# A change to a kernel

A Trainium2 kernel in Tile. Each change is traced through the code before it is run; then its result is given, and at the end why.

## The inputs

From the reference program:

~~~python
D_MODEL = 1024
BATCH = 1
SEQ = 1024
DEPTH = 1
DEC_BATCH = 8
DEC_SEQ = 1
PAST_LEN = 4096
PAGE_SIZE = 128
EXPAND = 2
D_MIX = EXPAND * D_MODEL
C_A = 3 * D_MIX // 8
HD_A = 64
H_A = C_A // HD_A
PATTERNS = ((128, 1), (512, 4), (2048, 16))
MAX_WINDOW = 2048
DIL_BLOCK = 128
C_B = D_MIX // 4
G_B = 8
SGU_CHUNK = 128
C_C = D_MIX - C_A - C_B
K_C = 128
H_C = C_C // K_C
V_C = C_C // H_C
HG_CHUNK = 16
SPLITS = (C_A,) * 4 + (C_B,) * 3 + (C_C,) * 4
N_IN = sum(SPLITS)
EPS = 1e-6
F32 = jnp.float32
kernel_name = 'hybrid_dilated_sgu_hgrn2_step'
_first_inputs = setup_inputs
_narrow_inputs = setup_inputs
_drawn_inputs = setup_inputs
def setup_inputs(seed: int = 0) -> dict:
    key = jax.random.key(seed)
    ks = jax.random.split(key, 18)
    nrm = jax.random.normal
    wbuf = min(MAX_WINDOW, PAST_LEN)
    return {
        'x_prompt': nrm(ks[0], (BATCH, SEQ, D_MODEL), F32),
        'x_sample': nrm(ks[1], (DEC_BATCH, DEC_SEQ, D_MODEL), F32),
        'cache_k': nrm(ks[2], (DEPTH, DEC_BATCH, wbuf, H_A, HD_A), F32),
        'cache_v': nrm(ks[3], (DEPTH, DEC_BATCH, wbuf, H_A, HD_A), F32),
        'state_hgrn': 0.5 * nrm(ks[4], (DEPTH, DEC_BATCH, H_C, K_C, V_C), F32),
        'norm_g': 1.0 + 0.02 * nrm(ks[5], (DEPTH, D_MODEL), F32),
        'w_in': nrm(ks[6], (DEPTH, D_MODEL, N_IN), F32) * D_MODEL ** -0.5,
        'q_norm_g': 1.0 + 0.02 * nrm(ks[7], (DEPTH, C_A), F32),
        'k_norm_g': 1.0 + 0.02 * nrm(ks[8], (DEPTH, C_A), F32),
        'sgu_ln_g': 1.0 + 0.02 * nrm(ks[9], (DEPTH, C_B), F32),
        'sgu_ln_b': 0.02 * nrm(ks[10], (DEPTH, C_B), F32),
        'sgu_w': nrm(ks[11], (DEPTH, G_B, SGU_CHUNK, SGU_CHUNK), F32) * SGU_CHUNK ** -0.5,
        'sgu_b': 0.02 * nrm(ks[12], (DEPTH, G_B, SGU_CHUNK), F32),
        'hgrn_lb_logits': 0.5 * nrm(ks[13], (DEPTH, C_C), F32),
        'hgrn_norm_g': 1.0 + 0.02 * nrm(ks[14], (DEPTH, C_C), F32),
        'w_out': nrm(ks[15], (DEPTH, D_MIX, D_MODEL), F32) * D_MIX ** -0.5,
    }
def setup_inputs(seed=0):
    import zlib
    import numpy as np
    out = dict(_first_inputs(seed))
    spreads = {}
    factors = {}
    for name, (base, spread) in spreads.items():
        noise = np.random.default_rng([zlib.crc32(name.encode()), seed]).standard_normal(out[name].shape)
        drawn = base * np.exp(spread * noise) if base else spread * noise
        out[name] = jnp.asarray(drawn.astype(out[name].dtype))
    for name, factor in factors.items():
        out[name] = (out[name] * factor).astype(out[name].dtype)
    return out
def setup_inputs(seed=0):
    out = dict(_narrow_inputs(seed))
    wider = {'q_norm_g': 12.0,
     'k_norm_g': 3.28,
     'sgu_ln_g': 3.24,
     'sgu_ln_b': 3.06,
     'sgu_b': 11.83,
     'hgrn_norm_g': 8.73}
    for name, times in wider.items():
        mean = out[name].mean()
        out[name] = (mean + times * (out[name] - mean)).astype(out[name].dtype)
    return out
def setup_inputs(seed=0):
    import zlib
    import numpy as np
    out = dict(_drawn_inputs(seed))
    spreads = {}
    factors = {'q_norm_g': 5.29}
    for name, (base, spread) in spreads.items():
        noise = np.random.default_rng([zlib.crc32(name.encode()), seed]).standard_normal(out[name].shape)
        drawn = base * np.exp(spread * noise) if base else spread * noise
        out[name] = jnp.asarray(drawn.astype(out[name].dtype))
    for name, factor in factors.items():
        out[name] = (out[name] * factor).astype(out[name].dtype)
    return out
~~~

## The kernel

This version passes the check below. Parts that the changes do not touch are left out, as marked.

~~~python
from contextlib import ExitStack
import numpy as np
import concourse.bass as bass
import concourse.tile as tile
from concourse import mybir
F32 = mybir.dt.float32
F32R = mybir.dt.float32r
BF16 = mybir.dt.bfloat16
U8 = mybir.dt.uint8
AF = mybir.ActivationFunctionType
ALU = mybir.AluOpType
AX = mybir.AxisListType
PSUM = bass.MemoryType.PSUM
DRAM = bass.MemoryType.DRAM
P = 128
D = 1024
KD = D // P
S = 1024
NT = S // P
NS = 8
L = S + NS
TC = L // 3
NW = 256
HA = 12
E = 64
CB = 512
HC = 6
EPS = 1e-6
WB = 2048
OFF_Q, OFF_K, OFF_V, OFF_AZ = 0, 768, 1536, 2304
OFF_BU, OFF_BV, OFF_BZ = 3072, 3584, 4096
OFF_CQ, OFF_CF, OFF_CI, OFF_CZ = 4608, 5376, 6144, 6912
# ... lines 33 to 39 stand in the diff
    c += ((d >= 0) & (d <= 512) & (d % 4 == 0))
    c += ((d >= 0) & (d <= 2048) & (d % 16 == 0))
    return c.astype(np.float32)
def shape_constants():
    i = np.arange(P)
    o = np.arange(NT)
    c = {}
    c["ident"] = np.eye(P, dtype=np.float32)
    c["cmask"] = _count(P * o[None, :, None] + i[None, None, :] - i[:, None, None])
    cq = _count(P * (NT - 1 - o)[None, :, None] + i[:, None, None] - i[None, None, :])
    c["nmask"] = np.where(cq > 0, 0.0, NEG).astype(np.float32)
    lm = np.zeros((P, len(LEVELS), 64), np.float32)
    for li, h in enumerate(LEVELS):
        t = (2 * h * np.arange(64 // h)[:, None] + h + np.arange(h)[None, :]).reshape(-1)
# ... lines 54 to 68 stand in the diff
    dbg = dbg or {}
    x_p = ins["x_prompt"][0]
    x_s = ins["x_sample"].rearrange("b o d -> (b o) d")
    w_in = ins["w_in"][0].rearrange("(k p) n -> p k n", p=P)
    def mm(out, lhsT, rhs, start, stop):
        nc.tensor.matmul(out, lhsT=lhsT, rhs=rhs, start=start, stop=stop)
    with tc.tile_pool(name="const", bufs=1) as cp, tc.tile_pool(name="sb", bufs=1) as sb, \
            tc.tile_pool(name="ps", bufs=1, space=PSUM) as pm:
        def wk(nm, shape=(P, L), dt=F32):
            return sb.tile(list(shape), dt, tag="wk", name=nm, bufs=N_WK)
        def inp(nm, shape=(P, L), dt=F32):
            return sb.tile(list(shape), dt, tag="in", name=nm, bufs=N_IN_SLOTS)
        def s2(nm, dt=F32, shape=(P, 512)):
# ... lines 82 to 87 stand in the diff
            return pm.tile([P, n], F32, tag=tag, name=nm, bufs=bufs)
        def p_proj(nm):
            return psum("proj", nm, 2)
        def p_tr(nm):
            return psum("tr", nm, 1)
        def p_st(nm):
# ... lines 94 to 101 stand in the diff
        table(EXPLN)
        def rstd(out, ss, scale, tmp):
            n = out.shape[0]
            nc.vector.tensor_scalar(tmp, ss, scale, EPS, ALU.mult, ALU.add)
            nc.scalar.activation(out, tmp, AF.Ln)
            nc.scalar.activation(out, out, AF.Exp, scale=-0.5)
            nc.vector.tensor_tensor(tmp, tmp, out, ALU.mult)
            nc.vector.tensor_tensor(tmp, tmp, out, ALU.mult)
            nc.vector.tensor_scalar(tmp, tmp, -0.5, 1.5, ALU.mult, ALU.add)
            nc.vector.tensor_tensor(out, out, tmp, ALU.mult)
        ident = cp.tile([P, P], F32, name="ident")
        nc.scalar.dma_start(ident, ins["ident"])
        ones = cp.tile([P, P], F32, name="ones")
# ... lines 115 to 119 left out
        ysT = cp.tile([P, 2 * KD, NS], F32, name="ysT")
        y_d = tc.dram_tile([2 * D, S], F32, name="y_scr")
        qkv_d = tc.dram_tile([3, NS, HA * E], F32, name="qkv_scr")
        last_dma = [None]
        def load_w(cols, nm):
            blk = []
            for i in range(KD // 2):
                raw = sb.tile([P, 2, NW], F32, tag="wraw", name=f"wr_{nm}_{i}", bufs=2)
                hi = sb.tile([P, 2, NW], F32R, tag="whi", name=f"wh_{nm}_{i}", bufs=6)
# ... lines 129 to 174 left out
        def proj_nat_s(blk, nm):
# ... lines 176 to 183 left out
            dst = small(f"sd_{nm}", NW, NS, tag="sdst")
# ... lines 185 to 196 left out
        cmask, nmask = (masks[:, i].rearrange("p a b -> p (a b)") for i in range(2))
        nc.gpsimd.dma_start(masks[:, 0], ins["cmask"])
        nc.gpsimd.dma_start(masks[:, 1], ins["nmask"])
        qkg = cp.tile([P, 2, 6], F32, name="qkg")
        nc.scalar.dma_start(qkg[:, 0, :], ins["q_norm_g"][0].rearrange("(a p) -> p a", p=P))
        nc.scalar.dma_start(qkg[:, 1, :], ins["k_norm_g"][0].rearrange("(a p) -> p a", p=P))
# ... lines 203 to 216 stand in the diff
                rstd(ss[:, 8:16], ss[:, 0:8], 1.0 / E, ss[:, 16:24])
                nat = nats[g // 2][:, 2 * (g % 2):2 * (g % 2) + 2, :]
                nc.vector.tensor_tensor(nat.rearrange("p a (b e) -> p (a b) e", e=E),
                                        ps.rearrange("p a (b e) -> p (a b) e", e=E),
                                        ss[:, 8:16, None].to_broadcast([P, 8, E]), ALU.mult)
                ko = small(f"ko{p}_{g}", 2 * P, tag="ko").rearrange("p (a b) -> p a b", a=2)
                nc.gpsimd.tensor_tensor(ko, nat[:, :, P:NW], kg[:, None, :].to_broadcast([P, 2, P]), ALU.mult)
# ... lines 224 to 232 stand in the diff
            V = []
            for j in range(2):
                vh = inp(f"vh{sp}_{j}", (P, NT, VW), F32R)
                vl = inp(f"vl{sp}_{j}", (P, NT, P), F32R)
                nc.gpsimd.memset(vh.rearrange("p t (h e) -> p t h e", h=2)[:, :, :, E].bitcast(F32), 1.0)
                V.append((vh, vl))
            for g in range(4):
# ... lines 240 to 246 stand in the diff
                for j in range(2):
                    vh, vl = V[j]
                    t2 = slice(2 * g, 2 * g + 2)
                    hi = vh[:, t2, :].rearrange("p a (h e) -> p a h e", h=2)[:, :, :, 0:E]
                    src = vr[:, :, j * P:(j + 1) * P].rearrange("p a (h e) -> p a h e", h=2)
                    nc.vector.tensor_copy(hi, src)
                    nc.gpsimd.tensor_tensor(vl[:, t2, :].rearrange("p a (h e) -> p a h e", h=2), src,
# ... lines 254 to 259 stand in the diff
            Z = [inp(f"az{sp}_{j}") for j in range(2)]
            for j in range(2):
                for c in range(3):
                    ps = p_proj(f"paz{sp}_{j}_{c}")
                    proj_T(blk, j * P, c, ps[:, :TC])
                    nc.scalar.copy(Z[j][:, c * TC:(c + 1) * TC], ps[:, :TC])
# ... lines 266 to 274 left out
        def qk_layout(p, nats):
            T = {(n, h): wk(f"{n}{p}_{h}", (P if n in ("KK", "QQ") else E + 1, S), F32R)
# ... lines 277 to 280 left out
            for w in (1, 0):
                for half in range(2):
# ... lines 283 to 285 left out
                    cs = slice(half * 512, half * 512 + 512)
                    for h in range(2):
# ... lines 288 to 292 left out
                        dst = a[o, cs] if w else T["Q1", h][0:E, cs]
                        nc.vector.scalar_tensor_tensor(dst, ps[r, :], g, a[r, cs].bitcast(F32), ALU.mult, ALU.subtract)
                        cp_dst = T["K1", h][0:E, cs] if w else a[o, cs]
                        nc.sync.dma_start(cp_dst.bitcast(F32), a[r, cs].bitcast(F32))
            return [[T[n, h] for n in ("KK", "QQ", "K1", "Q1")] for h in range(2)]
        def attn_head(p, h, tiles, V, z):
# ... lines 299 to 317 stand in the diff
                pv = p_pv(f"pv{p}_{h}_{qc}")
                nk = 4 * qc + 4
                for kb in range(nk):
                    q0 = max(kb, 4 * qc)
                    n = (4 * qc + 4 - q0) * P
                    qsl = slice(q0 * P, q0 * P + n)
                    nm = f"{p}_{h}_{qc}_{kb}"
                    st = p_st(f"st{nm}")
# ... lines 326 to 333 left out
                    nc.scalar.copy(phi[:, :n], e[:, :n])
                    nc.gpsimd.tensor_tensor(plo[:, :n], e[:, :n], phi[:, :n].bitcast(F32), ALU.subtract)
                    v1 = vh[:, kb, h * (E + 1):(h + 1) * (E + 1)]
                    c0 = (q0 - 4 * qc) * P
                    mm(pv[0:E + 1, c0:], v1, phi[:, :n], kb == 0, False)
                    mm(pv[0:E, c0:], vl[:, kb, h * E:(h + 1) * E], phi[:, :n], False, False)
# ... lines 340 to 353 stand in the diff
                attn_head(p, h, tiles[h], V, z)
            nc.sync.dma_start(y_d[p * P:(p + 1) * P, :], z[:, :S])
        def attention():
            for sp in range(3):
                n0 = qk_proj(2 * sp, blk_first if sp == 0 else None)
                V = v_proj(sp)
# ... lines 360 to 363 left out
        U32 = mybir.dt.uint32
        osT = cp.tile([P, HC, NS], F32, name="osT")
        zsT = cp.tile([P, HC, NS], F32, name="zsT")
        lmask = cp.tile([P, len(LEVELS), 64], BF16, name="lmask")
# ... lines 368 to 373 left out
        nc.scalar.dma_start(lg, ins["hgrn_lb_logits"][0].rearrange("(h v) -> v h", v=P))
        nc.vector.tensor_tensor(lb, lg, lg, ALU.subtract)
        nc.scalar.activation(lb, lb, AF.Exp)
        nc.vector.reciprocal(lb1, lb)
        nc.vector.tensor_tensor(lb, lb, lb1, ALU.mult)
        nc.vector.tensor_tensor(lb, lb, lb, ALU.subtract)
# ... lines 380 to 386 stand in the diff
        st_in = ins["state_hgrn"][0].rearrange("b h k v -> h k b v")
        st_new = outs["o_hs"][0].rearrange("b h k v -> h k b v")
        def c_proj_qf(h):
            blk = load_w([(OFF_CQ + h * P, P), (OFF_CF + h * P, P)], f"cqf{h}")
            f, q, kk = inp(f"f{h}"), inp(f"q{h}"), inp(f"k{h}")
            for j, dst in ((1, f), (0, q)):
                for c in range(3):
# ... lines 394 to 400 stand in the diff
                nc.scalar.activation(sg, q, AF.Sigmoid)
                table(EXPLN)
            nc.vector.tensor_tensor(q, q, sg, ALU.mult)
            nc.vector.tensor_scalar(kk, kk, lb1[:, h:h + 1], None, ALU.mult)
            nc.vector.tensor_scalar(f, f, lb1[:, h:h + 1], lb[:, h:h + 1], ALU.mult, ALU.add)
            return q, f, kk
        def c_proj_i(hp):
            blk = load_w([(OFF_CI + hp * NW, NW)], f"ci{hp}")
            V = [inp(f"V{hp}_{j}", (P, NT, P)) for j in range(2)]
# ... lines 410 to 415 left out
            st = proj_nat_s(blk, f"ci{hp}")
# ... lines 417 to 429 left out
        def halves(x, w, b=slice(0, S)):
            return x[:, b].rearrange("p (n two h) -> p n two h", two=2, h=w)
        def c_head(h, q, f, kk, V, z):
# ... lines 433 to 447 left out
            S0 = None
            for half in range(2):
                b = slice(half * 512, half * 512 + 512)
                T = []
                for li, w in enumerate(LEVELS):
                    t = s2(f"T{h}_{half}_{li}")
                    tv = halves(t, w, slice(0, 512))
# ... lines 455 to 463 left out
                    else:
                        fv = halves(f, w, b)
                        nc.gpsimd.tensor_copy(tv[:, :, 0, :], kv[:, :, 0, :])
                        nc.vector.tensor_tensor(tv[:, :, 1, :], fv[:, :, 1, :], qv[:, :, 1, :], ALU.mult)
                    T.append(t)
                pk = p_tr(f"pk{h}_{half}")
                for c in range(4):
                    cs = slice(half * 512 + c * P, half * 512 + (c + 1) * P)
                    nc.tensor.transpose(pk[:, c * P:(c + 1) * P], ki[:, cs], ident)
# ... lines 473 to 517 stand in the diff
                mm(pn, ones, sq, True, True)
                nc.scalar.activation(sq, pn, AF.Ln, scale=1.0 / P, bias=eps)
                nc.scalar.activation(sq, sq, AF.Exp, scale=-0.5)
                nc.vector.scalar_tensor_tensor(sq, po, gn[:, h:h + 1], sq, ALU.mult, ALU.mult)
                nc.gpsimd.tensor_tensor(z[:, b], z[:, b], sq, ALU.mult)
            nc.sync.dma_start(st_out[:, h, :], S0)
            nc.sync.dma_start(y_d[1280 + h * P:1280 + (h + 1) * P, :], z[:, :S])
        def c_step(h, q, f, kk, st):
# ... lines 526 to 529 left out
            ss = wk(f"ss{h}", (P, NS, P))
# ... lines 531 to 535 left out
            pd = p_tr(f"pd{h}")
            for b_ in range(NS):
                mm(pd[:, b_:b_ + 1], ss[:, b_, :], q[:, S + b_:S + b_ + 1], True, True)
            nc.scalar.copy(osT[:, h, :], pd[:, 0:NS])
        def hgrn():
            for hp in range(3):
                V, st = c_proj_i(hp)
                a = c_proj_qf(2 * hp)
# ... lines 544 to 552 stand in the diff
            pn = p_tr("pns")
            mm(pn[:, :n], ones, sq, True, True)
            nc.scalar.activation(sq, pn[:, :n], AF.Ln, scale=1.0 / P, bias=eps)
            nc.scalar.activation(sq, sq, AF.Exp, scale=-0.5)
            nc.vector.tensor_tensor(osT, osT, sq.rearrange("p (h b) -> p h b", b=NS), ALU.mult)
# ... lines 558 to 564 stand in the diff
            wt_hi, wt_lo = wk("wt_hi", (P, 8, P), F32R), wk("wt_lo", (P, 8, P), F32R)
            for j in range(2):
                ps = p_tr(f"wtp{j}").rearrange("p (a b) -> p a b", a=4)
                for i in range(4):
                    nc.tensor.transpose(ps[:, i, :], wn[:, 4 * j + i, :], ident)
# ... lines 570 to 630 left out
            U = []
            for j in range(2):
                U += [inp(f"u{j}_{i}") for i in range(2)]
                for nm, off in (("bz", OFF_BZ), ("bu", OFF_BU)):
                    blk = load_w([(off + j * NW, NW)], f"{nm}{j}")
                    for i in range(2):
                        for c in range(3):
                            ps = p_proj(f"p{nm}{j}_{i}_{c}")
                            proj_T(blk, i * P, c, ps[:, :TC])
                            us = U[2 * j + i][:, c * TC:(c + 1) * TC]
# ... lines 641 to 646 left out
                for i in range(2):
                    ct = 2 * j + i
                    u = U[ct]
                    for c2 in range(4):
                        ps = p_st(f"mx{ct}_{c2}").rearrange("p (a b) -> p a b", a=2)
                        for k in range(2):
                            cs = slice(ct * P, (ct + 1) * P)
# ... lines 654 to 658 left out
                        for hf in range(2):
                            r = slice(hf * E, (hf + 1) * E)
                            nc.vector.tensor_tensor(tb[r], ps[r, :, hf * P:(hf + 1) * P],
                                                    bT[r, ct:ct + 1, :].to_broadcast([E, 2, P]), ALU.add)
                        us = u[:, c2 * 256:(c2 + 1) * 256]
# ... lines 664 to 796 stand in the diff
                        nc.sync.dma_start(xr, x_p[ts_, cs])
                        K = []
# ... lines 799 to 811 stand in the diff
                            K += [(yh[:, i, :], yl[:, i, :]) for i in range(4)]
                        for k in range(KO):
                            hi, lo = W[k]
                            mm(ps[:, :NW], K[k][0], hi, k == 0, False)
                            mm(ps[:, :NW], K[k][0], lo, False, False)
# ... lines 817 to 819 left out
                    else:
# ... lines 821 to 826 left out
                        for k in range(KO):
                            hi, lo = W[k]
                            kk = order[k]
# ... lines 830 to 835 left out
                        nc.scalar.copy(xq, ps[32:32 + NS, :NW])
                        nc.vector.tensor_tensor(xq, xq, ps[0:NS, :NW], ALU.add)
                        nc.vector.tensor_tensor(xr, xr, xq, ALU.add)
                        nc.sync.dma_start(y_s[:, cs], xr)
        if "A" in parts:
# ... lines 841 to 851 stand in the diff
        "sgu_ln_g", "sgu_ln_b", "sgu_w", "sgu_b", "hgrn_lb_logits", "hgrn_norm_g", "w_out"]
_OUTS = [("o_yp", (1, 1024, 1024)), ("o_ys", (8, 1, 1024)), ("o_kp", (1, 1, 1024, 12, 64)),
         ("o_vp", (1, 1, 1024, 12, 64)), ("o_ks", (1, 8, 1, 12, 64)), ("o_vs", (1, 8, 1, 12, 64)),
         ("o_sgu", (1, 8, 1, 512)), ("o_hp", (1, 1, 6, 128, 128)), ("o_hs", (1, 8, 6, 128, 128))]
def kernel(**inputs):
# ... lines 857 to 862 left out
    ins = {n: nc.dram_tensor(f"in_{n}_dram", a.shape, mybir.dt.from_np(a.dtype), kind="ExternalInput").ap()
           for n, a in data.items()}
    outs = {n: nc.dram_tensor(f"out_{n}_dram", s, F32, kind="ExternalOutput").ap() for n, s in _OUTS}
# ... lines 866 to 869 left out
~~~

## The check

Each version is built for the chip and then run in the instruction-level simulator with its race detector on. The run must end, and the outputs must be finite and agree with the reference within bounds. A version can fail by a data race, a semaphore race, a deadlock, NaN or inf, wrong values, a read of memory that it has not written, or a refusal by the build. The simulator fills memory that was never written with NaN and refuses most reads of bytes that still belong to an earlier tile. Tile gives a tile its slot at its first write; tiles of one tag take their slots in the order in which the code first writes them, while other ready work may be reordered; a deadlock over slots is found when the kernel is built.

## Change 1, to the kernel above

~~~diff
--- before.py
+++ after.py
@@ -33,7 +33,7 @@
 LEVELS = (64, 32, 16, 8, 4, 2, 1)
 NEG = -3.0e38
 BIG = 3.0e38
-N_WK, N_IN_SLOTS, N_S2, N_S2B = 8, 9, 9, 3
+N_WK, N_IN_SLOTS, N_S2, N_S2B = 8, 8, 8, 3
 def _count(d):
     d = np.asarray(d)
     c = ((d >= 0) & (d <= 128)).astype(np.float32)
@@ -54,15 +54,11 @@
         lm[:, li, :] = (i[:, None] // (2 * h) == t[None, :] // (2 * h)) & (i[:, None] % (2 * h) < h)
     c["lmask"] = lm
     c["triu"] = (i[None, :] >= i[:, None]).astype(np.float32)
-    j = np.arange(16)[:, None]
-    back = np.concatenate([2048 - (1920 + j * 8 + np.arange(8)), 2048 - (1536 + 4 * (j * 6 + np.arange(6))),
-                           2048 - 16 * (j * 6 + np.arange(6)), np.zeros((16, 1), int)], 1)
+    back = np.stack([P - i, 512 - 4 * i, WB - 16 * i], 1)
     cnt = _count(back)
-    cnt[1:, 20] = 0
-    c["dcnt"] = np.tile(cnt, (NS, 1))
-    c["dneg"] = np.where(c["dcnt"][:, 20:21] > 0, 0.0, NEG).astype(np.float32)
-    c["dsel"] = np.repeat(np.eye(NS, dtype=np.float32), 16, 1)
-    c["dind"] = c["dsel"].T
+    cnt[96:, 1:] = 0
+    cnt[96, 1] = 3
+    c["dcnt"] = cnt
     return {k: np.ascontiguousarray(v) for k, v in c.items()}
 def hybrid_step(tc, ins, outs, parts=("A", "D", "B", "C", "O"), dbg=None):
     nc = tc.nc
@@ -82,6 +78,8 @@
             return sb.tile(list(shape), dt, tag="s2", name=nm, bufs=N_S2)
         def s2b(nm, dt=F32, shape=(P, 512)):
             return sb.tile(list(shape), dt, tag="s2b", name=nm, bufs=N_S2B)
+        def pq(nm, shape=(P, 512)):
+            return sb.tile(list(shape), F32, tag="pq", name=nm, bufs=4)
         def small(nm, n, p=P, dt=F32, bufs=2, tag=None):
             return sb.tile([p, n], dt, tag=tag or f"sm{n}", name=nm, bufs=bufs)
         def psum(tag, nm, bufs, n=512):
@@ -94,8 +92,10 @@
             return psum("st", nm, 2)
         def p_pv(nm):
             return psum("pv", nm, 1)
+        def p_dk(nm):
+            return psum("tr", nm, 1)
         def p_big(nm):
-            return psum("big", nm, 1, 1024)
+            return psum("big", nm, 2)
         def table(name):
             tc.keep_in_program_order(nc.scalar.preload_act_table_set(name))
         EXPLN = "natural_log_exp_and_others"
@@ -203,14 +203,14 @@
         nc.vector.tensor_scalar_mul(qkg[:, 0, :], qkg[:, 0, :], E ** -0.5)
         def qk_proj(p, blk=None):
             blk = blk or load_w([(OFF_Q + p * P, P), (OFF_K + p * P, P)], f"qk{p}")
-            kg = small(f"kg{p}", P, tag="kg")
+            kg = small(f"kg{p}", P, bufs=1, tag="kg")
             nc.scalar.dma_start(kg, ins["k_norm_g"][:, p * P:(p + 1) * P].partition_broadcast(P)[:, 0, :])
             nats = [inp(f"nat{p}_{i}", (P, 4, NW)) for i in range(2)]
             for g in range(4):
                 ps = p_proj(f"pqk{p}_{g}").rearrange("p (a b) -> p a b", a=2)
                 for j in range(2):
                     proj_nat(blk, 2 * g + j, ps[:, j, :])
-                sq = s2b(f"sq{p}_{g}")
+                sq = pq(f"sq{p}_{g}")
                 nc.scalar.activation(sq, ps.rearrange("p a b -> p (a b)"), AF.Square)
                 ss = small(f"ss{p}_{g}", 24)
                 nc.vector.tensor_reduce(ss[:, 0:8], sq.rearrange("p (a e) -> p a e", e=E), AX.X, ALU.add)
@@ -224,9 +224,23 @@
                 nc.sync.dma_start(new_k[2 * g * P:(2 * g + 2) * P, p * P:(p + 1) * P]
                                   .rearrange("(a q) c -> q a c", q=P), ko)
             st = proj_nat_s(blk, f"qk{p}")
+            gs = small(f"gs{p}", 2 * NW, NS, tag="gs", bufs=1)
+            nc.scalar.dma_start(gs[:, 0:P], ins["q_norm_g"][:, p * P:(p + 1) * P].partition_broadcast(NS)[:, 0, :])
+            nc.scalar.dma_start(gs[:, P:NW], ins["k_norm_g"][:, p * P:(p + 1) * P].partition_broadcast(NS)[:, 0, :])
+            nc.vector.tensor_scalar_mul(gs[:, 0:P], gs[:, 0:P], E ** -0.5)
+            nc.scalar.activation(gs[:, NW:], st, AF.Square)
+            ss = small(f"sss{p}", 24)
+            nc.vector.tensor_reduce(ss[0:NS, 0:4], gs[:, NW:].rearrange("p (a e) -> p a e", e=E), AX.X, ALU.add)
+            rstd(ss[0:NS, 8:12], ss[0:NS, 0:4], 1.0 / E, ss[0:NS, 16:20])
+            s3 = st.rearrange("p (a e) -> p a e", e=E)
+            nc.vector.tensor_tensor(s3, s3, ss[0:NS, 8:12, None].to_broadcast([NS, 4, E]), ALU.mult)
+            nc.vector.tensor_tensor(st, st, gs[:, 0:NW], ALU.mult)
             nc.sync.dma_start(qkv_d[0:2, :, p * P:(p + 1) * P].rearrange("a b c -> b a c"),
                               st.rearrange("p (a c) -> p a c", a=2))
+            nc.sync.dma_start(s_out("o_ks")[:, p * P:(p + 1) * P], st[:, P:NW])
             return nats
+        def s_out(n):
+            return outs[n][0, :, 0].rearrange("b h e -> b (h e)")
         VW = 2 * (E + 1)
         def v_proj(sp):
             blk = load_w([(OFF_V + sp * NW, NW)], f"v{sp}")
@@ -240,7 +254,7 @@
                 ps = p_proj(f"pv{sp}_{g}").rearrange("p (a b) -> p a b", a=2)
                 for j in range(2):
                     proj_nat(blk, 2 * g + j, ps[:, j, :])
-                vr = s2b(f"vr{sp}_{g}", shape=(P, 2, NW))
+                vr = pq(f"vr{sp}_{g}", (P, 2, NW))
                 nc.scalar.copy(vr, ps)
                 nc.sync.dma_start(new_v[2 * g * P:(2 * g + 2) * P, sp * NW:(sp + 1) * NW]
                                   .rearrange("(a q) c -> q a c", q=P), vr)
@@ -254,6 +268,7 @@
                                             hi.bitcast(F32), ALU.subtract)
             st = proj_nat_s(blk, f"v{sp}")
             nc.sync.dma_start(qkv_d[2, :, sp * NW:(sp + 1) * NW], st)
+            nc.sync.dma_start(s_out("o_vs")[:, sp * NW:(sp + 1) * NW], st)
             return V
         def az_proj(sp):
             blk = load_w([(OFF_AZ + sp * NW, NW)], f"az{sp}")
@@ -299,19 +314,23 @@
             KK, QQ, K1, Q1 = tiles
             vh, vl = V
             for qc in range(2):
-                M = small(f"M{p}_{h}_{qc}", 4, tag="M")
+                M = small(f"M{p}_{h}_{qc}", 12, tag="M")
                 for b in range(4 * qc, 4 * qc + 4):
                     n = (b + 1) * P
-                    ps = p_big(f"s2_{p}_{h}_{b}")
                     for c in range(0, n, 512):
-                        e = min(n, c + 512)
-                        mm(ps[:, c:e], QQ[:, b * P:(b + 1) * P], KK[:, c:e], True, True)
-                    nc.vector.tensor_tensor_reduce(
-                        out=ps[:, :n], in0=ps[:, :n], in1=nmask[:, S - n:], op0=ALU.add, op1=ALU.max,
-                        scale=1.0, scalar=NEG, accum_out=M[:, b % 4:b % 4 + 1])
+                        w = min(n - c, 512)
+                        ps = p_big(f"s2_{p}_{h}_{b}_{c}")
+                        mm(ps[:, :w], QQ[:, b * P:(b + 1) * P], KK[:, c:c + w], True, True)
+                        m = 2 * (b % 4) + c // 512
+                        nc.vector.tensor_tensor_reduce(
+                            out=ps[:, :w], in0=ps[:, :w], in1=nmask[:, S - n + c:S - n + c + w], op0=ALU.add,
+                            op1=ALU.max, scale=1.0, scalar=NEG, accum_out=M[:, m:m + 1])
+                if qc:
+                    nc.vector.tensor_reduce(M[:, 8:12], M[:, 0:8].rearrange("p (b c) -> p b c", c=2), AX.X, ALU.max)
+                M = M[:, 8:12] if qc else M[:, 0:8:2]
                 pt = p_tr(f"pm{p}_{h}_{qc}")
                 nc.tensor.transpose(pt[0:4, 0:P], M, ident)
-                mr = small(f"mr{p}_{h}_{qc}", P, 4, F32R, tag="mr")
+                mr = small(f"mr{p}_{h}_{qc}", P, 4, F32R, bufs=1, tag="mr")
                 nc.scalar.mul(mr, pt[0:4, 0:P], -1.0)
                 nc.sync.dma_start(Q1[E:E + 1, qc * 512:qc * 512 + 512].bitcast(F32), mr.bitcast(F32))
             for qc in range(2):
@@ -340,14 +359,13 @@
                     mm(pv[0:E + 1, c0:], v1, plo[:, :n], False, kb == nk - 1)
                 r = slice(h * E, (h + 1) * E)
                 cs = slice(qc * 512, qc * 512 + 512)
-                dr = s2b(f"dr{p}_{h}_{qc}", shape=(1, 512))
+                yo, rd, dr = (s2b(f"{n}{p}_{h}_{qc}", shape=sh) for n, sh in (("yo", (P, 512)), ("rd", (P, 512)), ("dr", (1, 512))))
+                nc.scalar.copy(yo[0:E, :], pv[0:E, :])
                 nc.scalar.activation(dr, pv[E:E + 1, :], AF.Ln)
                 nc.scalar.activation(dr, dr, AF.Exp, scale=-1.0)
-                rd = s2b(f"rd{p}_{h}_{qc}")
                 nc.gpsimd.partition_broadcast(rd[0:E, :], dr, channels=E)
-                yo = s2b(f"yo{p}_{h}_{qc}")
-                nc.vector.tensor_tensor(yo[r, :], pv[0:E, :], rd[0:E, :], ALU.mult)
-                nc.vector.tensor_tensor(z[r, cs], z[r, cs], yo[r, :], ALU.mult)
+                nc.vector.tensor_tensor(rd[r, :], yo[0:E, :], rd[0:E, :], ALU.mult)
+                nc.vector.tensor_tensor(z[r, cs], z[r, cs], rd[r, :], ALU.mult)
         def attn_core(p, nats, V, z):
             tiles = qk_layout(p, nats)
             for h in range(2):
@@ -380,7 +398,7 @@
         nc.vector.tensor_scalar(lb1, lb, -1.0, 1.0, ALU.mult, ALU.add)
         At = []
         for i in range(2):
-            a = cp.tile([P, 2, P], F32, name=f"At{i}")
+            a = cp.tile([P, P], F32, name=f"At{i}")
             nc.gpsimd.memset(a, 0.0)
             At.append(a)
         st_out = outs["o_hp"][0, 0].rearrange("h k v -> k h v")
@@ -394,7 +412,7 @@
                     ps = p_proj(f"pc{h}_{j}_{c}")
                     proj_T(blk, j * P, c, ps[:, :TC])
                     nc.scalar.copy(dst[:, c * TC:(c + 1) * TC], ps[:, :TC])
-            sg = wk(f"sg{h}")
+            sg = inp(f"sg{h}")
             with tc.high_priority():
                 nc.scalar.activation(kk, f, AF.Sigmoid, scale=-1.0)
                 nc.scalar.activation(f, f, AF.Sigmoid)
@@ -473,45 +491,36 @@
                 kT = s2b(f"kT{h}_{half}")
                 nc.scalar.copy(kT, pk)
                 po = p_pv(f"po{h}_{half}")
-                for c2 in range(2):
-                    lv = p_big(f"lv{h}_{half}_{c2}").rearrange("p (c n) -> p c n", c=2)
-                    dg = p_st(f"dg{h}_{half}_{c2}")
-                    us = p_st(f"us{h}_{half}_{c2}")
-                    A = At[c2]
-                    for i in range(2):
-                        c = 2 * c2 + i
-                        ls = slice(c * P, (c + 1) * P)
-                        cs = slice(half * 512 + c * P, half * 512 + (c + 1) * P)
-                        for li, w in enumerate(LEVELS):
-                            m = 64 if w == 64 else P
-                            mm(lv[0:m, i, li * 64:(li + 1) * 64], T[li][:, c * P:c * P + m],
-                               halves(T[li], w, ls)[:, :, 1, :], True, True)
-                        mm(dg[:, i * P:(i + 1) * P], kk[:, cs], q[:, cs], True, True)
-                    nc.scalar.copy(A[0:64, :, 64:P], lv[0:64, :, 0:64])
+                for c in range(4):
+                    g = half * 4 + c
+                    ls = slice(c * P, (c + 1) * P)
+                    cs = slice(g * P, (g + 1) * P)
+                    lv = p_big(f"lv{h}_{g}")
+                    for li, w in enumerate(LEVELS):
+                        m = 64 if w == 64 else P
+                        mm(lv[0:m, li * 64:(li + 1) * 64], T[li][:, c * P:c * P + m],
+                           halves(T[li], w, ls)[:, :, 1, :], True, True)
+                    dg = p_st(f"dg{h}_{g}")
+                    mm(dg[:, 0:P], kk[:, cs], q[:, cs], True, True)
+                    mm(dg[:, P:2 * P], kT[:, ls], V[:, g, :], True, True)
+                    A = At[g % 2]
+                    nc.scalar.copy(A[0:64, 64:P], lv[0:64, 0:64])
                     for li, w in enumerate(LEVELS):
                         if w < 64:
-                            n = 64 // w
                             nc.vector.copy_predicated(
-                                A.rearrange("p c (n two h) -> p c n two h", two=2, h=w)[:, :, :, 1, :],
-                                lmask[:, li, :].bitcast(mybir.dt.uint16).rearrange("p (n h) -> p n h", h=w)[:, None].to_broadcast([P, 2, n, w]),
-                                lv[:, :, li * 64:(li + 1) * 64].rearrange("p c (n h) -> p c n h", h=w))
-                    nc.vector.copy_predicated(A, ident.bitcast(U32)[:, None, :].to_broadcast([P, 2, P]),
-                                              dg[:, 0:2 * P].rearrange("p (c s) -> p c s", c=2))
-                    for i in range(2):
-                        c = 2 * c2 + i
-                        g = half * 4 + c
-                        ls = slice(c * P, (c + 1) * P)
-                        cs = slice(g * P, (g + 1) * P)
-                        mm(us[:, i * P:(i + 1) * P], kT[:, ls], V[:, g, :], True, True)
-                        mm(po[:, ls], V[:, g, :], A[:, i, :], True, S0 is None)
-                        if S0 is not None:
-                            mm(po[:, ls], S0, eG[:, cs], False, True)
-                        S1 = small(f"S{h}_{g}", P, tag="S", bufs=3)
-                        if S0 is None:
-                            nc.vector.tensor_copy(S1, us[:, i * P:(i + 1) * P])
-                        else:
-                            nc.vector.scalar_tensor_tensor(S1, S0, eL[:, g:g + 1], us[:, i * P:(i + 1) * P], ALU.mult, ALU.add)
-                        S0 = S1
+                                halves(A, w, slice(0, P))[:, :, 1, :],
+                                lmask[:, li, :].bitcast(mybir.dt.uint16).rearrange("p (n h) -> p n h", h=w),
+                                lv[:, li * 64:(li + 1) * 64].rearrange("p (n h) -> p n h", h=w))
+                    nc.vector.copy_predicated(A, ident.bitcast(U32), dg[:, 0:P])
+                    mm(po[:, ls], V[:, g, :], A, True, S0 is None)
+                    if S0 is not None:
+                        mm(po[:, ls], S0, eG[:, cs], False, True)
+                    S1 = small(f"S{h}_{g}", P, tag="S", bufs=2)
+                    if S0 is None:
+                        nc.vector.tensor_copy(S1, dg[:, P:2 * P])
+                    else:
+                        nc.vector.scalar_tensor_tensor(S1, S0, eL[:, g:g + 1], dg[:, P:2 * P], ALU.mult, ALU.add)
+                    S0 = S1
                 sq = s2b(f"csq{h}_{half}")
                 nc.scalar.activation(sq, po, AF.Square)
                 pn = p_tr(f"pn{h}_{half}")
@@ -544,9 +553,11 @@
                 Z = c_proj_z(hp)
                 c_head(2 * hp, *a, V[0], Z[0])
                 c_step(2 * hp, *a, st)
+                decode(2 * hp)
                 a = c_proj_qf(2 * hp + 1)
                 c_head(2 * hp + 1, *a, V[1], Z[1])
                 c_step(2 * hp + 1, *a, st)
+                decode(2 * hp + 1)
             n = HC * NS
             sq = small("ssq", n, bufs=1)
             nc.scalar.activation(sq, osT.rearrange("p h b -> p (h b)"), AF.Square)
@@ -558,7 +569,7 @@
             nc.vector.tensor_tensor(osT, osT, gn[:, :, None].to_broadcast([P, HC, NS]), ALU.mult)
             nc.vector.tensor_tensor(ysT[:, 10:16, :], osT, zsT, ALU.mult)
         def sgu():
-            triu = small("triu", P, tag="kg")
+            triu = small("triu", P, bufs=1, tag="kg")
             nc.scalar.dma_start(triu, ins["triu"])
             wn = wk("wn", (P, 8, P))
             nc.scalar.dma_start(wn, ins["sgu_w"][0].rearrange("g t s -> t g s"))
@@ -664,133 +675,102 @@
                         nc.gpsimd.tensor_tensor(us, us, tb.rearrange("p a b -> p (a b)"), ALU.mult)
                     nc.vector.tensor_tensor(ysT[:, 6 + ct, :], ysT[:, 6 + ct, :], u[:, S:L], ALU.mult)
             return U
-        CA = HA * E
-        CH = CA // 2
-        HH = HA // 2
-        def decode(after):
-            cns = {}
-            for nm in ("dcnt", "dneg", "dsel", "dind"):
-                cns[nm] = small(nm, ins[nm].shape[1], ins[nm].shape[0], bufs=1, tag=nm)
-                nc.scalar.dma_start(cns[nm], ins[nm])
-            NR = 21
-            rows = [("w", i) for i in range(8)] + [("m", i) for i in range(6)] + [("f", i) for i in range(6)] + [("n", 0)]
-            def load(cache, new, nm, j):
-                hs = slice(j * CH, (j + 1) * CH)
-                for slot, (kind, i) in enumerate(rows):
-                    t = s2(f"{nm}{j}_{slot}", shape=(P, CH))
-                    if kind == "n":
-                        nc.gpsimd.memset(t, 0.0)
-                    with tc.issue_after(after.ins):
-                        for b in range(NS):
-                            dst = t[b * 16:(b + 1) * 16, :]
-                            cb = cache[0, b].rearrange("r h e -> r (h e)")[:, hs]
-                            if kind == "w":
-                                src = cb[1920:2048].rearrange("(j i) c -> j i c", i=8)[:, i, :]
-                            elif kind == "m":
-                                src = cb[1536:1920].rearrange("(j i f) c -> j i f c", i=6, f=4)[:, i, 0, :]
-                            elif kind == "f":
-                                src = cb[0:1536].rearrange("(j i f) c -> j i f c", i=6, f=16)[:, i, 0, :]
-                            else:
-                                dst, src = t[b * 16:b * 16 + 1, :], new[b:b + 1, :]
-                            nc.sync.dma_start(dst, src)
-                    yield slot, t
-            def he(t):
-                return t.rearrange("p (h e) -> p h e", e=E)
-            pt3 = p_tr("pdt")
-            nc.sync.dma_start(outs["o_vs"][0, :, 0].rearrange("b h e -> b (h e)"), qkv_d[2])
-            for j in range(2):
-                hs = slice(j * CH, (j + 1) * CH)
-                x, gx, sq = (s2(f"{n}{j}", shape=(40, CH)) for n in ("dx", "dgx", "dsq"))
-                nc.gpsimd.memset(x, 1.0)
-                nc.gpsimd.memset(gx, 1.0)
-                with tc.issue_after(after.ins):
-                    nc.sync.dma_start(x[0:NS, :], qkv_d[0, :, hs])
-                    nc.sync.dma_start(x[32:32 + NS, :], qkv_d[1, :, hs])
-                    nc.sync.dma_start(gx[0:NS, :], ins["q_norm_g"][:, hs].partition_broadcast(NS)[:, 0, :])
-                    nc.sync.dma_start(gx[32:32 + NS, :], ins["k_norm_g"][:, hs].partition_broadcast(NS)[:, 0, :])
-                nc.vector.tensor_scalar_mul(gx[0:NS, :], gx[0:NS, :], E ** -0.5)
-                sm = small(f"dsm{j}", 3 * HH, 40, bufs=1, tag="dsm")
-                nc.vector.tensor_tensor(sq, x, x, ALU.mult)
-                nc.vector.tensor_reduce(sm[:, 0:HH], he(sq), AX.X, ALU.add)
-                rstd(sm[:, HH:2 * HH], sm[:, 0:HH], 1.0 / E, sm[:, 2 * HH:])
-                nc.vector.tensor_tensor(he(x), he(x), sm[:, HH:2 * HH, None].to_broadcast([40, HH, E]), ALU.mult)
-                nc.vector.tensor_tensor(x, x, gx, ALU.mult)
-                nc.sync.dma_start(outs["o_ks"][0, :, 0].rearrange("b h e -> b (h e)")[:, hs], x[32:32 + NS, :])
-                qb = s2(f"qb{j}", shape=(P, CH))
-                ps = p_st(f"pqb{j}")
-                mm(ps[:, :CH], cns["dsel"], x[0:NS, :], True, True)
-                nc.scalar.copy(qb, ps[:, :CH])
-                sc = small(f"dsc{j}", NR * HH, bufs=1, tag="dsc").rearrange("p (n h) -> p n h", h=HH)
-                for slot, t in load(ins["cache_k"], x[32:32 + NS, :], "dk", j):
-                    nc.gpsimd.tensor_tensor(t, t, qb, ALU.mult)
-                    nc.vector.tensor_reduce(sc[:, slot, :], he(t), AX.X, ALU.add)
-                nc.vector.tensor_scalar(sc[:, NR - 1, :], sc[:, NR - 1, :], cns["dneg"], None, ALU.add)
-                mx = small(f"dmx{j}", HH, bufs=1, tag="dmx")
-                nc.vector.tensor_reduce(mx, sc.rearrange("p n h -> p h n"), AX.X, ALU.max)
-                pt = p_st(f"pmx{j}")
-                nc.tensor.transpose(pt[0:HH, 0:P], mx, ident)
-                mb = small(f"dmb{j}", P + NS, HH, bufs=1, tag="dmb")
-                nc.vector.tensor_reduce(mb[:, P:], pt[0:HH, 0:P].rearrange("p (b j) -> p b j", j=16), AX.X, ALU.max)
-                nc.vector.tensor_copy(mb[:, 0:P].rearrange("p (b j) -> p b j", j=16),
-                                      mb[:, P:, None].to_broadcast([HH, NS, 16]))
-                pt2 = p_st(f"pmb{j}")
-                nc.tensor.transpose(pt2[:, 0:HH], mb[:, 0:P], ident[0:HH, 0:HH])
-                nc.vector.tensor_copy(mx, pt2[:, 0:HH])
-                nc.vector.tensor_tensor(sc, sc, mx[:, None, :].to_broadcast([P, NR, HH]), ALU.subtract)
-                nc.scalar.activation(sc, sc, AF.Exp)
-                nc.vector.tensor_tensor(sc, sc, cns["dcnt"][:, :, None].to_broadcast([P, NR, HH]), ALU.mult)
-                acc = s2(f"dacc{j}", shape=(P, CH + HH))
-                nc.vector.tensor_reduce(acc[:, CH:], sc.rearrange("p n h -> p h n"), AX.X, ALU.add)
-                for slot, t in load(ins["cache_v"], qkv_d[2, :, hs], "dv", j):
-                    dst = acc[:, 0:CH] if slot == 0 else t
-                    nc.gpsimd.tensor_tensor(he(dst), he(t), sc[:, slot, :, None].to_broadcast([P, HH, E]), ALU.mult)
-                    if slot > 0:
-                        nc.vector.tensor_tensor(acc[:, 0:CH], acc[:, 0:CH], t, ALU.add)
-                os_ = s2(f"dos{j}", shape=(NS, CH + HH))
-                po = p_st(f"pdo{j}")
-                mm(po[0:NS, 0:CH + HH], cns["dind"], acc, True, True)
-                nc.scalar.copy(os_, po[0:NS, 0:CH + HH])
-                nc.vector.reciprocal(os_[:, CH:], os_[:, CH:])
-                nc.vector.tensor_tensor(he(os_[:, 0:CH]), he(os_[:, 0:CH]),
-                                        os_[:, CH:, None].to_broadcast([NS, HH, E]), ALU.mult)
-                for i in range(3):
-                    c = (3 * j + i) * NS
-                    nc.tensor.transpose(pt3[:, c:c + NS], os_[:, i * P:(i + 1) * P], ident[0:NS, 0:NS])
-            nc.vector.tensor_tensor(ysT[:, 0:6, :], ysT[:, 0:6, :],
-                                    pt3[:, 0:6 * NS].rearrange("p (c b) -> p c b", b=NS), ALU.mult)
+        cns = {}
+        for nm in ("dcnt",):
+            cns[nm] = cp.tile(list(ins[nm].shape), F32, name=nm)
+            nc.scalar.dma_start(cns[nm], ins[nm])
+        def decode(p):
+            ROWS = ((P, 1920, 1), (96, 1536, 4), (96, 0, 16))
+            ch = slice(p * P, (p + 1) * P)
+            def dk(nm, shape=(P, 4, P)):
+                return sb.tile(list(shape), F32, tag="pq", name=nm, bufs=4)
+            def rows(cache, new, bb, nm):
+                for kind, (n, r0, step) in enumerate(ROWS):
+                    t = dk(f"{nm}{p}_{bb}_{kind}")
+                    src = cache[0].rearrange("b r h e -> r b (h e)")[r0:r0 + n * step, 4 * bb:4 * bb + 4, ch]
+                    nc.sync.dma_start(t[0:n], src[0:n * step:step])
+                    if kind == 1:
+                        nc.sync.dma_start(t[n:n + 1], new[None, 4 * bb:4 * bb + 4, ch])
+                        n += 1
+                    yield kind, n, t
+            sc = small(f"dsc{p}", 48, bufs=1, tag="dsc").rearrange("p (k a) -> p k a", k=3)
+            nc.gpsimd.memset(sc, NEG)
+            for bb in range(2):
+                qr = dk(f"dq{p}_{bb}", (1, 4, P))
+                nc.sync.dma_start(qr, qkv_d[0, None, 4 * bb:4 * bb + 4, ch])
+                qb = dk(f"dqb{p}_{bb}")
+                nc.gpsimd.partition_broadcast(qb.rearrange("p b c -> p (b c)"), qr.rearrange("p b c -> p (b c)"))
+                for kind, n, t in rows(ins["cache_k"], qkv_d[1], bb, "dk"):
+                    nc.gpsimd.tensor_tensor(t[0:n], t[0:n], qb[0:n], ALU.mult)
+                    nc.vector.tensor_reduce(sc[0:n, kind, 8 * bb:8 * bb + 8], t[0:n].rearrange("p b (h e) -> p (b h) e", e=E),
+                                            AX.X, ALU.add)
+            mx = small(f"dmx{p}", 32, bufs=1, tag="dmx")
+            nc.vector.tensor_reduce(mx[:, 0:16], sc.rearrange("p k a -> p a k"), AX.X, ALU.max)
+            pt = p_dk(f"pmx{p}")
+            nc.tensor.transpose(pt[0:16, 0:P], mx[:, 0:16], ident)
+            mb = small(f"dmb{p}", P + 1, 16, bufs=1, tag="dmb")
+            nc.vector.tensor_reduce(mb[:, P:], pt[0:16, 0:P], AX.X, ALU.max)
+            nc.vector.tensor_copy(mb[:, 0:P], mb[:, P:].to_broadcast([16, P]))
+            pt2 = p_dk(f"pmb{p}")
+            nc.tensor.transpose(pt2[:, 0:16], mb[:, 0:P], ident[0:16, 0:16])
+            nc.vector.tensor_tensor(sc, sc, pt2[:, None, 0:16].to_broadcast([P, 3, 16]), ALU.subtract)
+            nc.scalar.activation(sc, sc, AF.Exp)
+            nc.vector.tensor_tensor(sc, sc, cns["dcnt"][:, :, None].to_broadcast([P, 3, 16]), ALU.mult)
+            nc.vector.tensor_reduce(mx[:, 16:32], sc.rearrange("p k a -> p a k"), AX.X, ALU.add)
+            pd = p_dk(f"pdn{p}")
+            mm(pd[:, 0:16], ones, mx[:, 16:32], True, True)
+            nc.vector.reciprocal(mx[:, 16:32], pd[:, 0:16])
+            pa = p_dk(f"pda{p}")
+            for bb in range(2):
+                for kind, n, t in rows(ins["cache_v"], qkv_d[2], bb, "dv"):
+                    tv = t[0:n].rearrange("p b (h e) -> p (b h) e", e=E)
+                    nc.gpsimd.tensor_tensor(tv, tv, sc[0:n, kind, 8 * bb:8 * bb + 8, None].to_broadcast([n, 8, E]), ALU.mult)
+                    if kind == 0:
+                        acc = t
+                    else:
+                        nc.vector.tensor_tensor(acc[0:n], acc[0:n], t[0:n], ALU.add)
+                for b in range(4):
+                    mm(pa[:, 4 * bb + b:4 * bb + b + 1], acc[:, b, :], ones[:, 0:1], True, True)
+            for h in range(2):
+                r = slice(h * E, (h + 1) * E)
+                nc.vector.tensor_tensor(mx[r, 0:NS], pa[r, 0:NS], mx[r, 16 + h:32:2], ALU.mult)
+            nc.vector.tensor_tensor(ysT[:, p, :], ysT[:, p, :], mx[:, 0:NS], ALU.mult)
         def out_proj(U):
             w_o = ins["w_out"][0].rearrange("(k p) n -> p k n", p=P)
             y_p, y_s = outs["o_yp"][0], outs["o_ys"].rearrange("b o d -> (b o) d")
             KO = 2 * KD
             order = [0, 1, 2, 3, 4, 5, 10, 11, 12, 13, 14, 15, 6, 7, 8, 9]
-            YT = {}
+            YT = []
+            yb = [sb.tile([P, 8, 4, P], F32, tag="h", name=f"yb{j}", bufs=4) for j in range(2)]
             for t in range(NT):
                 ts_ = slice(t * P, (t + 1) * P)
-                for nm, r0 in (("A", 0), ("C", 1280)):
-                    if t < 2:
-                        y = inp(f"y{nm}{t}", (P, 6, P))
-                    else:
-                        if nm == "A" and t % 2 == 0:
-                            yb = sb.tile([P, 2, 2, 6, P], F32, tag="h", name=f"yb{t}", bufs=4)
-                        y = yb[:, t % 2, 0 if nm == "A" else 1]
-                    nc.sync.dma_start(y, y_d[r0:r0 + 768, ts_].rearrange("(k p) s -> p k s", p=P))
-                    YT[nm, t] = y
+                for i, parts in enumerate((((0, 0, 4),), ((4, 0, 2), (10, 2, 2)), ((12, 0, 4),))):
+                    j = 3 * (t - 3) + i
+                    y = s2(f"y{t}_{i}", shape=(P, 4, P)) if t < 3 else yb[j // 8][:, j % 8]
+                    for ct, o, n in parts:
+                        nc.sync.dma_start(y[:, o:o + n, :], y_d[ct * P:(ct + n) * P, ts_].rearrange("(k p) s -> p k s", p=P))
+                    YT.append(y)
             y2 = sb.tile([P, KO, 40], F32R, tag="hs2", name="y2", bufs=1)
             for nb in range(4):
                 cs = slice(nb * NW, (nb + 1) * NW)
                 W = []
-                for i in range(4):
-                    hi, lo = wk(f"woh{nb}_{i}", (P, 4, NW), F32R), wk(f"wol{nb}_{i}", (P, 4, NW), F32R)
-                    for j in range(2):
-                        raw = sb.tile([P, 2, NW], F32, tag="wraw", name=f"wor{nb}_{i}_{j}", bufs=2)
-                        k0 = order[4 * i + 2 * j]
-                        nc.sync.dma_start(raw, w_o[:, k0:k0 + 2, cs])
-                        nc.scalar.copy(hi[:, 2 * j:2 * j + 2, :], raw)
-                        nc.gpsimd.tensor_tensor(lo[:, 2 * j:2 * j + 2, :], raw,
-                                                hi[:, 2 * j:2 * j + 2, :].bitcast(F32), ALU.subtract)
-                    W += [(hi[:, j, :], lo[:, j, :]) for j in range(4)]
+                if nb % 2:
+                    wh, wl = (sb.tile([P, KO, NW], F32R, tag="h", name=f"wo{n}{nb}", bufs=4) for n in "hl")
+                for i in range(8):
+                    if nb % 2:
+                        hi, lo = wh[:, 2 * i:2 * i + 2, :], wl[:, 2 * i:2 * i + 2, :]
+                    else:
+                        if i % 2 == 0:
+                            wh, wl = (wk(f"wo{n}{nb}_{i}", (P, 4, NW), F32R) for n in "hl")
+                        hi, lo = (w[:, 2 * (i % 2):2 * (i % 2) + 2, :] for w in (wh, wl))
+                    raw = sb.tile([P, 2, NW], F32, tag="wraw", name=f"wor{nb}_{i}", bufs=2)
+                    k0 = order[2 * i]
+                    nc.sync.dma_start(raw, w_o[:, k0:k0 + 2, cs])
+                    nc.scalar.copy(hi, raw)
+                    nc.gpsimd.tensor_tensor(lo, raw, hi.bitcast(F32), ALU.subtract)
+                    W += [(hi[:, j, :], lo[:, j, :]) for j in range(2)]
                 for t in range(NT + 1):
-                    ps = p_proj(f"po{nb}_{t}") if t % 2 else p_st(f"po{nb}_{t}")
+                    ps = p_proj(f"po{nb}_{t}")
                     if t < NT:
                         ts_ = slice(t * P, (t + 1) * P)
                         xr = small(f"xr{nb}_{t}", NW, tag="ko")
@@ -799,13 +779,10 @@
                         for piece in range(4):
                             yh = sb.tile([P, 4, P], F32R, tag="whi", name=f"yh{nb}_{t}_{piece}", bufs=6)
                             yl = sb.tile([P, 4, P], F32R, tag="wlo", name=f"yl{nb}_{t}_{piece}", bufs=6)
-                            k = 4 * piece
                             if piece == 3:
                                 src = [(slice(i, i + 1), U[i][:, None, ts_]) for i in range(4)]
-                            elif piece == 1:
-                                src = [(slice(0, 2), YT["A", t][:, 4:6, :]), (slice(2, 4), YT["C", t][:, 0:2, :])]
                             else:
-                                src = [(slice(0, 4), YT["A", t][:, 0:4, :] if piece == 0 else YT["C", t][:, 2:6, :])]
+                                src = [(slice(0, 4), YT[3 * t + piece])]
                             for sl, y in src:
                                 nc.scalar.copy(yh[:, sl, :], y)
                                 nc.vector.tensor_tensor(yl[:, sl, :], y, yh[:, sl, :].bitcast(F32), ALU.subtract)
@@ -841,11 +818,8 @@
             attention()
         if "C" in parts:
             hgrn()
-            after = last_dma[0]
         if "B" in parts:
             U = sgu()
-        if "D" in parts:
-            decode(after)
         if "O" in parts:
             out_proj(U)
 _INS = ["x_prompt", "x_sample", "cache_k", "cache_v", "state_hgrn", "norm_g", "w_in", "q_norm_g", "k_norm_g",
~~~

### Trace

1. The diff in order, a line each.
 - Constants: `N_IN_SLOTS` 9 to 8 (tag "in"), `N_S2` 9 to 8 (tag "s2").
 - `shape_constants`: "dcnt" becomes [128, 3]; "dneg", "dsel", "dind" go.
 - New `pq` (tag "pq", 4 slots of 2048 bytes); `p_dk` on PSUM tag "tr"; `p_big` becomes 2 slots of 512 columns.
 - `qk_proj`: kg to 1 slot, sq moved to pq, new tile gs [8, 512], sample q/k normalised before `qkv_d`, `o_ks` written here.
 - `v_proj`: vr moved to pq; `o_vs` written from `st`.
 - `attn_head`: maxima per 512 columns in M [128, 12]; mr to 1 slot; yo, rd, dr reordered on tag "s2b".
 - `At` to [P, P]; `sg` from "wk" to "in"; `c_head` loops over four blocks, S to 2 slots.
 - `hgrn` calls `decode(p)` for each head index; triu to 1 slot.
 - `decode` rewritten; `out_proj` keeps y in "s2" and "h", and weights in "wk" or "h".
 - The `after` handling and the late decode call go.

2. Decode constants. `back` columns are 128-i, 512-4i and 2048-16i. Kind 0 reads cache rows 1920..2047 (distances 128..1), kind 1 reads 1536+4i for i<96 (512..132), kind 2 reads 16i for i<96 (2048..528). No distance repeats. `cnt[96:, 1:] = 0` then `cnt[96, 1] = 3` gives the new key, distance 0, its three patterns. This agrees with `_count(0)` = 3.

3. Sample q/k in `qk_proj`. `st` is [8, 256], q in columns 0..127, k in 128..255. Square goes to `gs[:, NW:]`, the reduce gives 4 sums, `rstd` uses columns 0:4, 8:12, 16:20 of `ss`, all inside 24. Gains are `gs[:, 0:NW]`, both halves written by DMA, the q half scaled by E**-0.5. `qkv_d` and `o_ks` are written after. `s_out` is defined below its first textual use but before any call. Closed.

4. Attention maxima. For qc=0, b=0..3 gives n=128..512, one piece each, columns 0,2,4,6; `M[:, 0:8:2]` reads exactly those. For qc=1, n=640..1024, two pieces; the last has c=512, w=512, m=7. All 8 columns are written before the reduce into 8:12. Mask slice `S - n + c` for n=640, c=512, w=128 is 896..1023. Each matmul stays in one bank of 512 fp32. PSUM banks: proj 2, tr 1, st 2, pv 1, big 2, total 8. Closed.

5. Attention tail. `yo[0:E]` is copied from PSUM, dr written, then rd by broadcast: three first writes on three "s2b" slots. `rd[r]` for h=1 writes partitions 64..127 from inputs at partitions 0..63, both inputs starting in quadrant 0. No two SBUF inputs start in different quadrants, and `z[r]` with `rd[r]` start alike. Closed.

6. `c_head`. One lv bank holds 7*64=448 columns; dg uses columns 0..255 of one bank, each by a single matmul. The second start clears bits and not data, as the Trainium skill's PSUM page states, and dg accumulates nothing. S has 2 slots: S1 is written while S0 is read, then S0 dies. Closed.

7. Slots of "in" in `hgrn`. Printed tiles for one head: V0, V1, f, q, k, sg, Z0 and Z1, eight for 8 slots. In the second head f, q, k and sg reuse those of the first, last read in `c_head` and `c_step`. Does attention exceed 8? nat 2, V 4, Z 2 make 8. The call order at lines 360 to 363 is left out, so this is not settled beyond the printed tiles.

8. `decode` tiles. In bb=0: qr, qb, t0, t1 take 4 "pq" slots; t2 needs qr's, released after `partition_broadcast`. In the value loop acc, t1 and t2 fit. `sc` is memset to NEG, so rows past n hold -3e38; less a modest maximum this stays finite and Exp gives 0. acc has 128 written partitions from kind 0; `acc[0:97]` and `acc[0:96]` add the rest. PSUM tiles pt, pt2, pd, pa use the one "tr" slot in turn, and each is read before the next is written. `mx[r, 16 + h:32:2]` is 8 columns, index 2*batch+h, matching a = 8*bb+2*b+h. Closed.

9. Space. Added: pq 4*2048=8192, gs 2048, M 2*32=64: 10304 bytes. Removed: "in" 4160, "s2" 2048, kg 512, mr 512, S 512, At 1024, decode smalls 1856-896=960: 9728. Net about +576 bytes. The "h" tag asks 4096*4=16384 bytes per slot now; its other users are left out, so the total cannot be formed.

10. `out_proj`, the y tiles. The line is `y = s2(f"y{t}_{i}", shape=(P, 4, P)) if t < 3 else yb[j // 8][:, j % 8]`. Each t has three parts. t=0 makes y0_0, y0_1, y0_2; t=1 makes three; t=2 makes y2_0, y2_1, y2_2. That is 9 tiles of tag "s2". `N_S2` is now 8. For t=3, j=0..2; for t=7, j=12..14; these are inside 16 places of yb.

11. Is any of the first eight released before the ninth is written? They are read by `src = [(slice(0, 4), YT[3 * t + piece])]` inside `for nb in range(4)`. So y0_0 is read at nb=0, 1, 2 and 3, t=0, piece 0; its release depends on the nb=3 read. The same holds for all eight: y2_1 is last read at nb=3, t=2, piece 1. No slot is released before nb=3, t=0.

12. What needs the ninth? y2_2 is `YT[8]`, read at nb=0, t=2, piece 2 by `nc.scalar.copy(yh[:, sl, :], y)`. Can nb=3, t=0 run first? The yh tiles are tag "whi" with 6 slots and are first written in code order, so yh3_0_0 comes after yh0_2_2. The write of yh0_2_2 needs y2_2, whose DMA needs a slot freed by a nb=3 read. The cycle is y2_2 DMA, yh0_2_2, yh3_0_0, release of y0_0, y2_2 DMA. The first write of y2_2 is in straight code and depends on no reordering choice.

13. Could some y tile be outside the tag? `s2` still reads `tag="s2"`, `bufs=N_S2`, and no override is passed. Nine distinct names are made. The suspicion holds.

14. Remaining in `out_proj`. "h": yb0, yb1, then wh1 and wl1 fill 4; wh3 and wl3 wait for nb=1's readers, which precede. "wk": nb=0 makes 8 tiles over 8 slots, and nb=2 reuses them. Order [0..5, 10..15, 6..9] matches parts (0..3), (4,5,10,11), (12..15). No further fault.

15. Weighing. Steps 10 to 12 give nine simultaneously live tiles on eight slots, certain on every schedule and met when slots are assigned at build. The space growth of step 9 is small and cannot be totalled, so it is only possible. The forecast is a deadlock over slots of tag "s2", found by the build.

Verdict before the run: it deadlocks (chance of passing: 3 in 100).

### Result

The version deadlocked.

~~~text
DeadlockException: Deadlock detected!
Tile y2_2_13352 (needed by I-13353, InstDMACopy from kernel.py::751) is waiting for a slot of tag 's2' of pool 'sb' (bufs=8); all of that tag's slots are held by y0_0_13333, y0_1_13335, y0_2_13338, y1_0_13340, y1_1_13342, y1_2_13345, y2_0_13347, y2_1_13349.
Tile xr0_4_13716 (needed by I-13717, InstDMACopy from kernel.py::777) is waiting for a slot of tag 'ko' of pool 'sb' (bufs=2); all of that tag's slots are held by xr0_2_13566, xr0_3_13641.
Tile woh2_0_14732 (needed by I-14736, InstTensorCopy from kernel.py::769) is waiting for a slot of tag 'wk' of pool 'sb' (bufs=8); all of that tag's slots are held by woh0_0_13375, woh0_2_13385, woh0_4_13395, woh0_6_13405, wol0_0_13376, wol0_2_13386, wol0_4_13396, wol0_6_13406.
Tile wor2_2_14744 (needed by I-14745, InstDMACopy from kernel.py::768) is waiting for a slot of tag 'wraw' of pool 'sb' (bufs=2); all of that tag's slots are held by wor2_0_14734, wor2_1_14738.
If the tiles on a line above must be live at the same time, raise bufs= for their tag or give some of them another tag.
  line 840, in kernel: with tile.TileContext(nc) as tc:
~~~

## Trying a fix

Steps 10 to 12 found this fault: the message's first line is their ninth tile, `y2_2`, waiting with `y0_0` to `y2_1` on all 8 "s2" slots. The two `yb` tiles have 16 places, of which 15 are used; the spare can hold `y2_2` without another slot.

~~~diff
--- before.py
+++ after.py
@@ -746,6 +746,6 @@
                 ts_ = slice(t * P, (t + 1) * P)
                 for i, parts in enumerate((((0, 0, 4),), ((4, 0, 2), (10, 2, 2)), ((12, 0, 4),))):
-                    j = 3 * (t - 3) + i
-                    y = s2(f"y{t}_{i}", shape=(P, 4, P)) if t < 3 else yb[j // 8][:, j % 8]
+                    j = 3 * t + i - 8
+                    y = s2(f"y{t}_{i}", shape=(P, 4, P)) if j < 0 else yb[j // 8][:, j % 8]
                     for ct, o, n in parts:
                         nc.sync.dma_start(y[:, o:o + n, :], y_d[ct * P:(ct + n) * P, ts_].rearrange("(k p) s -> p k s", p=P))
~~~

Of 24 y tiles, eight go to the eight "s2" slots and j = 0 to 15 fill both `yb` tiles exactly; `YT` keeps its order. The patch adds no bytes. The lines for `xr0_4`, `woh2_0` and `wor2_2` should go with the first, since their holders wait on `y2_2`. What remains is what the deadlock may hide: the untotalled space, or values in the rewritten `decode`. Passing is likelier than not. Chance of passing: 80 in 100.

The patched version passed the check.

The run confirms that eight "s2" slots and the 16 `yb` places suffice, and that the deadlock hid no second fault from the check; the patched version was not run on a chip. The patch cures the fault and gives up no part of the change. Setting `N_S2` back to 9 would also hold `y2_2`, at 2048 more bytes per partition, but would take back part of a line of the change; whether those bytes fit was not tried.

## Why change 1 failed

The rule comes from the check text: a tile gets its slot at its first write, so that write waits while every slot of the tag holds a tile still in use. Before the change these loads did not use "s2" at all: t < 2 made four tiles with `inp`, beside the four of `U` on nine "in" slots, and later t went into three `yb` tiles on the four "h" slots.

On a chip. The build stops while the instructions are being ordered, so no program exists and nothing reaches a chip.

The trace in hindsight. The forecast was right; step 10 decided it, and steps 11 and 12 supplied the lifetimes and the cycle. One side detail is false. Step 7 says "f, q, k and sg reuse those of the first, last read in `c_head` and `c_step`"; sg is last read earlier, in `nc.vector.tensor_tensor(q, q, sg, ALU.mult)` of `c_proj_qf`. That does not change the count of eight tiles, which also takes Z0 and Z1 to be tiles of "in"; the lines of `c_proj_z` that would show this are left out. Steps 7 and 9 left the attention slots and the space total open because lines are left out. The patched version differs from the failing one only in how y is placed, so it settles both: the slots suffice and the space fits.

To carry over. When a change lowers a tag's `bufs` or puts other tiles on the tag, count the tiles of the tag that must be live at the same time, here those that every pass of the later loop reads, and compare the count with the slots.
